# A change to a kernel

A Trainium2 kernel in Tile for eight cores. Each change is traced through the code before it is run; then its result is given, and at the end why.

## The inputs

From the reference program:

~~~python
D_MODEL = 1024
BATCH = 1
SEQ = 1024
DEPTH = 1
MIX_WIDTH = D_MODEL
CONV_WIDTH = MIX_WIDTH // 2
CONV_GROUPS = 8
CONV_GROUP_DIM = CONV_WIDTH // CONV_GROUPS
CONV_K = 3
SB_WIDTH = MIX_WIDTH - CONV_WIDTH
SB_HEADS = 8
SB_HEAD_DIM = SB_WIDTH // SB_HEADS
Q_BLOCK = 128
PROJ_WIDTH = 3 * CONV_WIDTH + 3 * SB_WIDTH
N_GROUPS = 4
EXPERTS_PER_GROUP = 8
N_EXPERTS = N_GROUPS * EXPERTS_PER_GROUP
TOP_K = 2
D_EXPERT = D_MODEL // 2
DISPATCH_BLOCK = 256
EPS = 1e-6
kernel_name = "hymba_conv_stickbreak_hiermoe"
_drawn_inputs = setup_float32
def setup_float32(seed: int = 0) -> dict:
    key = jax.random.key(0)
    ks = jax.random.split(key, 20)
    f32 = jnp.float32
    nrm = lambda k, shape, s: jax.random.normal(k, shape, f32) * s
    gain = lambda k, shape: 1.0 + 0.02 * jax.random.normal(k, shape, f32)
    return {
        "x": jax.random.normal(ks[0], (BATCH, SEQ, D_MODEL), f32),
        "norm_mix_w": gain(ks[1], (DEPTH, D_MODEL)),
        "w_in": nrm(ks[2], (DEPTH, D_MODEL, PROJ_WIDTH), D_MODEL ** -0.5),
        "conv_w": nrm(ks[3], (DEPTH, CONV_K, CONV_WIDTH), CONV_K ** -0.5),
        "q_norm_w": gain(ks[4], (DEPTH, SB_HEAD_DIM)),
        "k_norm_w": gain(ks[5], (DEPTH, SB_HEAD_DIM)),
        "group_norm_conv_w": gain(ks[6], (DEPTH, CONV_GROUPS, CONV_GROUP_DIM)),
        "group_norm_attn_w": gain(ks[7], (DEPTH, SB_HEADS, SB_HEAD_DIM)),
        "w_out": nrm(ks[8], (DEPTH, MIX_WIDTH, D_MODEL), MIX_WIDTH ** -0.5),
        "norm_ffn_w": gain(ks[9], (DEPTH, D_MODEL)),
        "w_group": nrm(ks[10], (DEPTH, D_MODEL, N_GROUPS), D_MODEL ** -0.5),
        "b_group": nrm(ks[11], (DEPTH, N_GROUPS), 0.01),
        "w_expert": nrm(ks[12], (DEPTH, D_MODEL, N_EXPERTS), D_MODEL ** -0.5),
        "b_expert": nrm(ks[13], (DEPTH, N_EXPERTS), 0.01),
        "w1": nrm(ks[14], (DEPTH, N_EXPERTS, D_MODEL, D_EXPERT), D_MODEL ** -0.5),
        "w3": nrm(ks[15], (DEPTH, N_EXPERTS, D_MODEL, D_EXPERT), D_MODEL ** -0.5),
        "w2": nrm(ks[16], (DEPTH, N_EXPERTS, D_EXPERT, D_MODEL), D_EXPERT ** -0.5),
    }
def setup_float32(seed=0):
    import zlib
    import numpy as np
    out = dict(_drawn_inputs(seed))
    spreads = {}
    factors = {'q_norm_w': 4.857,
     'k_norm_w': 4.541,
     'group_norm_conv_w': 3.256,
     'group_norm_attn_w': 3.355,
     'norm_ffn_w': 3.024,
     'b_group': 6.345,
     'b_expert': 5.432}
    for name, (base, spread) in spreads.items():
        noise = np.random.default_rng([zlib.crc32(name.encode()), seed]).standard_normal(out[name].shape)
        drawn = base * np.exp(spread * noise) if base else spread * noise
        out[name] = __import__('jax').numpy.asarray(drawn.astype(out[name].dtype))
    for name, factor in factors.items():
        out[name] = (out[name] * factor).astype(out[name].dtype)
    return out
def setup_inputs():
    return {k: jnp.asarray(v).astype(jnp.bfloat16) for k, v in setup_float32(0).items()}
~~~

## The kernel

This version passes the check below. Parts that the changes do not touch are left out, as marked.

~~~python
import concourse.bass as bass
import concourse.tile as tile
from concourse import mybir
from concourse.kernels.custom_comms.operand import get_peer_info
from concourse.libnrt import ArmIdentity
BF = mybir.dt.bfloat16
F32 = mybir.dt.float32
I32 = mybir.dt.int32
F16 = mybir.dt.float16
ALU = mybir.AluOpType
ACTF = mybir.ActivationFunctionType
AX = mybir.AxisListType
GROUPS = [list(range(8))]
EPS = 1e-6
C8 = ("core_a", "core_b", "hbm")
NS = 96
JS = (128, 128, 64)
JT = len(JS)
JC = sum(JS)
CORES = {}
for _k in range(128):
    _a = ArmIdentity(_k, n=128)
    CORES[_a.logical] = _a.pa
def input_shard_spec():
    return {
        "conv_w": (None, None, C8),
        "group_norm_conv_w": (None, C8, None),
        "group_norm_attn_w": (None, C8, None),
    }
def kernel(tc, ins, outs):
    nc = tc.nc
    out = outs[0]
    x = ins["x"][0]
    w_in = ins["w_in"][0]
    w_out = ins["w_out"][0]
    pid = nc.sync.partition_id()
    xh_dram = nc.dram_tensor("xh_all", [1024, 1024], BF)
    cpool_cm = tc.sbuf_pool(name="const", bufs=1)
    cp = cpool_cm.__enter__()
    wpool_cm = tc.sbuf_pool(name="weights", bufs=1)
    wp = wpool_cm.__enter__()
    front_cm = tc.sbuf_pool(name="front", bufs=1)
    fp = front_cm.__enter__()
    work_cm = tc.sbuf_pool(name="work", bufs=2)
    wk = work_cm.__enter__()
    win = fp.tile([128, 8, 384], BF, name="win")
    seg = [1536, 2048, 0, 512, 1024, 2560]
    w2t = wp.tile([128, 8, 4, 512], BF, name="w2t")
    w2f = w2t[:].rearrange("p e m f -> p (e m f)")
    xt = [w2f[:, i * 1024:(i + 1) * 1024] for i in range(8)]
    rows = cp.tile([24, 128], BF, name="rows")
    brow = cp.tile([1, 512], BF, name="brow")
    nc.sync.dma_start(out=xt[0], in_=x[0:128, :])
    for s, b in enumerate(seg):
        nc.sync.dma_start(
            out=win[:, :, s * 64:(s + 1) * 64],
            in_=w_in[:, bass.ds(pid * 64 + b, 64)].rearrange("(k p) c -> p k c", p=128),
        )
    nc.scalar.dma_start(out=rows[0:8, :], in_=ins["norm_mix_w"][0].rearrange("(k p) -> k p", p=128))
    nc.scalar.dma_start(out=rows[8:16, :], in_=ins["norm_ffn_w"][0].rearrange("(k p) -> k p", p=128))
    nc.scalar.dma_start(out=rows[16:17, 0:64], in_=ins["group_norm_conv_w"][0])
    nc.scalar.dma_start(out=rows[16:17, 64:128], in_=ins["group_norm_attn_w"][0])
    nc.scalar.dma_start(out=brow[0:1, 0:64], in_=ins["conv_w"][0, 1:2, :])
    nc.scalar.dma_start(out=brow[0:1, 64:128], in_=ins["conv_w"][0, 0:1, :])
    nc.scalar.dma_start(out=brow[0:1, 128:192], in_=ins["conv_w"][0, 2:3, :])
    nc.scalar.dma_start(out=brow[0:1, 192:256], in_=ins["q_norm_w"][:, :])
    nc.scalar.dma_start(out=brow[0:1, 256:320], in_=ins["k_norm_w"][:, :])
    nc.scalar.dma_start(out=brow[0:1, 320:324], in_=ins["b_group"][:, :])
    nc.scalar.dma_start(out=brow[0:1, 324:356], in_=ins["b_expert"][:, :])
    for i in range(1, 8):
        nc.sync.dma_start(out=xt[i], in_=x[i * 128:(i + 1) * 128, :])
    wout = wp.tile([128, 8, 1024], BF, name="wout")
    nc.sync.dma_start(out=wout[0:64], in_=w_out[0:512, :].rearrange("(c p) d -> p c d", p=64))
    nc.sync.dma_start(out=wout[64:128], in_=w_out[512:1024, :].rearrange("(c p) d -> p c d", p=64))
    wr = cp.tile([128, 8, 36], BF, name="wr")
    nc.scalar.dma_start(out=wr[:, :, 0:4], in_=ins["w_group"][0].rearrange("(k p) c -> p k c", p=128))
    nc.scalar.dma_start(out=wr[:, :, 4:36], in_=ins["w_expert"][0].rearrange("(k p) c -> p k c", p=128))
    xown = cp.tile([128, 1024], BF, name="xown")
    nc.sync.dma_start(out=xown[:], in_=x[bass.ds(pid * 128, 128), :])
    w1s, w3s, w2s = [], [], []
    w13 = wp.tile([128, 8, 8, 512], BF, name="w13")
    for e in range(4):
# ... lines 83 to 85 left out
        w3s.append(b)
        nc.sync.dma_start(out=a, in_=ins["w1"][0, bass.ds(pid * 4 + e, 1)].rearrange("o (k p) h -> p (o k) h", p=128))
        nc.sync.dma_start(out=b, in_=ins["w3"][0, bass.ds(pid * 4 + e, 1)].rearrange("o (k p) h -> p (o k) h", p=128))
    for e in range(4, 8):
        nc.sync.dma_start(out=w2t[:, e], in_=ins["w2"][0, bass.ds(pid // 2 * 8 + e, 1), :, bass.ds(pid % 2 * 512, 512)].rearrange("o (k p) h -> p (o k) h", p=128))
    pidv = nc.vector.partition_id()
    zb = cp.tile([128, 128], BF, name="zb")
    nc.gpsimd.memset(zb[:], 0.0)
    ob = cp.tile([128, 128], BF, name="ob")
    nc.gpsimd.memset(ob[:], 1.0)
    zf = cp.tile([128, 128], F32, name="zf")
    nc.gpsimd.memset(zf[:], 0.0)
    def diag(name, base, src, dt):
        t = cp.tile([128, 128], dt, name=name)
        nc.gpsimd.affine_select(out=t[:], in_=src[:], pattern=[[1, 128]], compare_op=ALU.not_equal,
                                fill=1.0, base=base, channel_multiplier=-1)
        return t
    identb = diag("identb", 0, zb, BF)
    identf = diag("identf", 0, zf, F32)
# ... lines 105 to 108 left out
    maskb = cp.tile([128, 128], BF, name="maskb")
    nc.gpsimd.affine_select(out=maskb[:], in_=zb[:], pattern=[[-1, 128]], compare_op=ALU.is_gt,
                            fill=-30000.0, base=0, channel_multiplier=1)
    tri = cp.tile([128, 128], BF, name="tri")
    nc.gpsimd.affine_select(out=tri[:], in_=ob[:], pattern=[[1, 128]], compare_op=ALU.is_gt,
                            fill=0.0, base=0, channel_multiplier=-1)
    iota16 = cp.tile([128, JC + 64], F16, name="iota16")
    nc.gpsimd.iota(iota16[:, 0:JC], pattern=[[1, JC]], base=0, channel_multiplier=0, allow_small_or_imprecise_dtypes=True)
    nc.gpsimd.iota(iota16[:, JC:], pattern=[[1, 64]], base=JC - 64, channel_multiplier=0, allow_small_or_imprecise_dtypes=True)
    pidx = cp.tile([128, 1], F32, name="pidx")
    nc.gpsimd.iota(pidx[:], pattern=[[1, 1]], base=0, channel_multiplier=1, allow_small_or_imprecise_dtypes=True)
    tbase = cp.tile([128, 8], F32, name="tbase")
    nc.gpsimd.iota(tbase[:], pattern=[[128, 8]], base=0, channel_multiplier=0, allow_small_or_imprecise_dtypes=True)
    mhalf = cp.tile([128, 8], F32, name="mhalf")
    nc.gpsimd.memset(mhalf[:], -0.5)
    def rsq(dst, src):
        n = src.shape[-1]
        nc.gpsimd.tensor_tensor(out=dst, in0=src, in1=mhalf[:, 0:n], op=ALU.pow)
    ps_cm = tc.psum_pool(name="psA", bufs=1)
    pp = ps_cm.__enter__()
    def warm(pool, cnt, name):
        w = pool.tile([128, 512], F32, name=name, bufs=8 if name == "bank" else 1)
        for _ in range(cnt):
            nc.tensor.matmul(w[:, 0:128], zb[:], zb[:], start=True, stop=True)
    warm(pp, 60, "bank")
    vecs = cp.tile([128, 24], F32, name="vecs")
    pv = pp.tile([128, 512], F32, name="bank", bufs=8)
    nc.tensor.matmul(pv[:, 0:17], rows[0:17, :], identb[0:17, 0:17], start=True, stop=True)
    nc.vector.tensor_copy(out=vecs[:, 0:17], in_=pv[:, 0:17])
    bc = cp.tile([128, 512], F32, name="bc")
    pb = pp.tile([128, 512], F32, name="bank", bufs=8)
    nc.tensor.matmul(pb[:, 0:356], ob[0:1, :], brow[0:1, 0:356], start=True, stop=True)
    nc.vector.tensor_copy(out=bc[:, 0:356], in_=pb[:, 0:356])
    gqk = cp.tile([128, 64], F32, name="gqk")
    nc.vector.tensor_mul(out=gqk[:], in0=bc[:, 192:256], in1=bc[:, 256:320])
    w3c = bc[:, 0:192].rearrange("p (i c) -> p i c", i=3)
    gn = vecs[:, 16:17]
    Wh = fp.tile([128, 8, 384], BF, name="Wh")
    Wl = fp.tile([128, 8, 384], BF, name="Wl")
    for k in range(8):
        nc.scalar.activation(out=Wh[:, k], in_=win[:, k], func=ACTF.Copy, scale=vecs[:, k:k + 1])
        nc.vector.scalar_tensor_tensor(out=Wl[:, k], in0=win[:, k], scalar=vecs[:, k:k + 1], in1=Wh[:, k],
                                       op0=ALU.mult, op1=ALU.subtract)
    wrg = cp.tile([128, 8, 36], F32, name="wrg")
    for k in range(8):
        nc.gpsimd.tensor_scalar(out=wrg[:, k], in0=wr[:, k], scalar1=vecs[:, 8 + k:9 + k], scalar2=None, op0=ALU.mult)
    QKT = fp.tile([128, 8, 3, 128], BF, name="QKT")
    ytx = cp.tile([128, 8, 256], BF, name="ytx")
    yrx = cp.tile([128, 8, 256], BF, name="yrx")
    msx = fp.tile([128, 8], F32, name="msx")
    rstd = fp.tile([128, 8], F32, name="rstd")
    Ths, Tls, dvs, prs_, yns, scs = [], [], [], [], [], []
    W = [{} for _ in range(8)]
    def stats(lo, hi):
        for i in range(lo, hi):
            jx = wk.tile([128, 1024], BF, name="jx", bufs=1)
            nc.scalar.activation(out=jx[:], in_=xt[i], func=ACTF.Square, scale=1.0 / 32, accum_out=msx[:, i:i + 1])
        nc.gpsimd.tensor_scalar(out=msx[:, lo:hi], in0=msx[:, lo:hi], scalar1=EPS, scalar2=None, op0=ALU.add)
        rsq(rstd[:, lo:hi], msx[:, lo:hi])
    def a1(i):
        pT = pp.tile([128, 8, 128], BF, name="bank", bufs=8)
        for k in range(8):
            nc.tensor.transpose(pT[:, k], xt[i][:, k * 128:(k + 1) * 128], identb[:])
        xT = wk.tile([128, 8, 128], BF, name="xT", bufs=3)
        nc.vector.tensor_copy(out=xT[:], in_=pT[:])
        W[i]["xT"] = xT
    def a2(i, l):
        if l == 0:
            W[i]["pj"] = pp.tile([128, 512], F32, name="bank", bufs=8)
        pj, xT = W[i]["pj"], W[i]["xT"]
        w = (Wh, Wl)[l]
        for k in range(8):
            nc.tensor.matmul(pj[:, 0:384], xT[:, k], w[:, k], start=(l == 0 and k == 0), stop=(l == 1 and k == 7))
        if l == 1:
            pr = wk.tile([128, 576], F32, name="pr", bufs=3)
            nc.scalar.activation(out=pr[:, 0:384], in_=pj[:, 0:384], func=ACTF.Copy, scale=rstd[:, i:i + 1])
            W[i]["pr"] = pr
    def b1(i):
        pr = W[i]["pr"]
        st = wk.tile([128, 2], F32, name="st")
        sq = wk.tile([128, 2, 64], F32, name="sq")
# ... lines 190 to 192 left out
        rqk = wk.tile([128, 2], F32, name="rqk")
        rsq(rqk[:], st[:])
        W[i]["rqk"] = rqk
        u = wk.tile([128, 64], F32, name="u")
        nc.gpsimd.tensor_mul(out=u[:], in0=pr[:, 192:256], in1=pr[:, 256:320])
        W[i]["u"] = u
    def b2(i):
        pr, rqk, u = W[i]["pr"], W[i]["rqk"], W[i]["u"]
        kn = wk.tile([128, 64], F32, name="kn")
        nc.vector.scalar_tensor_tensor(out=kn[:], in0=pr[:, 64:128], scalar=rqk[:, 1:2], in1=gqk[:],
                                       op0=ALU.mult, op1=ALU.mult)
        qk = wk.tile([128, 3, 128], BF, name="qk")
# ... lines 205 to 214 left out
        Th = fp.tile([128, 192], BF, name=f"Th{i % 4}")
        Tl = fp.tile([128, 192], BF, name=f"Tl{i % 4}")
        nc.scalar.copy(out=Th[:], in_=pr[:, 320:512])
        W[i]["Th"], W[i]["Tl"] = Th, Tl
    def b2t(i):
        nc.vector.tensor_sub(out=W[i]["Tl"][:], in0=W[i]["pr"][:, 320:512], in1=W[i]["Th"][:])
    def b3q(i):
        qk = W[i]["qk"]
        pq = pp.tile([128, 3, 128], BF, name="bank", bufs=8)
        for a in range(3):
            nc.tensor.transpose(pq[:, a], qk[:, a], identb[:])
        nc.scalar.copy(out=QKT[:, i], in_=pq[:])
    def b3s(i):
        Th, Tl = W[i]["Th"], W[i]["Tl"]
        sh = pp.tile([128, 128], F32, name="bank", bufs=8)
        nc.tensor.matmul(sh[:], S1[:], Th[:, 0:128], start=True, stop=False)
        if i > 0:
            Ph, Pl = W[i - 1]["Th"], W[i - 1]["Tl"]
            nc.tensor.matmul(sh[:], E1[:], Ph[:, 0:128], start=False, stop=False)
            nc.tensor.matmul(sh[:], E1[:], Pl[:, 0:128], start=False, stop=False)
            nc.tensor.matmul(sh[:, 64:128], E2[:], Ph[:, 128:192], start=False, stop=False, skip_group_check=True)
            nc.tensor.matmul(sh[:, 64:128], E2[:], Pl[:, 128:192], start=False, stop=False, skip_group_check=True)
        nc.tensor.matmul(sh[:, 64:128], S2[:], Th[:, 128:192], start=False, stop=False, skip_group_check=True)
        nc.tensor.matmul(sh[:, 64:128], S2[:], Tl[:, 128:192], start=False, stop=False, skip_group_check=True)
        nc.tensor.matmul(sh[:], S1[:], Tl[:, 0:128], start=False, stop=True)
        W[i]["sh"] = sh
    def b4(i):
        pr, sh = W[i]["pr"], W[i]["sh"]
        dv = fp.tile([128, 64], F32, name=f"dv{i}")
        nc.vector.tensor_sub(out=dv[:], in0=sh[:, 0:64], in1=pr[:, 320:384])
        yn = wk.tile([128, 128], F32, name="yn", bufs=8)
        sc = wk.tile([128, 2], F32, name="sc", bufs=8)
        nc.vector.tensor_add(out=yn[:, 0:64], in0=sh[:, 64:128], in1=pr[:, 512:576])
        nc.gpsimd.tensor_mul(out=yn[:, 0:64], in0=yn[:, 0:64], in1=pr[:, 128:192])
        W[i]["dv"], W[i]["yn"], W[i]["sc"] = dv, yn, sc
    def b5(i):
        yn, sc = W[i]["yn"], W[i]["sc"]
        sq3 = wk.tile([128, 64], F32, name="sq3")
        nc.vector.tensor_tensor_reduce(out=sq3[:], in0=yn[:, 0:64], in1=yn[:, 0:64], scale=1.0 / 64, scalar=EPS,
                                       op0=ALU.mult, op1=ALU.add, accum_out=sc[:, 0:1])
        rcc = wk.tile([128, 1], F32, name="rcc")
        rsq(rcc[:], sc[:, 0:1])
        nc.gpsimd.tensor_scalar(out=yn[:, 0:64], in0=yn[:, 0:64], scalar1=rcc[:, 0:1], scalar2=None, op0=ALU.mult)
    units = []
    for i in range(8):
        n = (i + 1) * 128
        units += [(i, 512, n), (i, 0, 512)] if n > 512 else [(i, 0, n)]
    U = [{} for _ in units]
    def c1(j):
# ... lines 264 to 269 left out
        z = pp.tile([128, 512], F32, name="bank", bufs=8)
        qs = QKT[:, i, 0]
        zz = z[:, 0:m].rearrange("p (t s) -> p t s", s=128)
        nc.tensor.matmul(zz, qs, QKT[:, ka:kb_, 1], start=True, stop=False)
        if hi_k == n:
            nc.tensor.matmul(z[:, m - 128:m], identb[:], maskb[:], start=False, stop=False, skip_group_check=True)
        nc.tensor.matmul(zz, qs, QKT[:, ka:kb_, 2], start=False, stop=True)
        kap = wk.tile([128, 512], F32, name="kap")
        nc.scalar.activation(out=kap[:, 0:m], in_=z[:, 0:m], func=ACTF.Sigmoid, scale=-0.125)
        U[j]["kap"] = kap
    def c1s(j):
        if not 0 <= j < len(units):
            return
        i, lo_k, hi_k = units[j]
        m = hi_k - lo_k
        kap = U[j]["kap"]
        Pt = wk.tile([128, 512], F32, name="Pt", bufs=3)
        U[j]["Pt"] = Pt
        init = 1.0 if hi_k == (i + 1) * 128 else U[j - 1]["Pt"][:, 0:1]
        nc.vector.tensor_tensor_scan(out=Pt[:, 0:m][:, ::-1], data0=kap[:, 0:m][:, ::-1],
                                     data1=kap[:, 0:m][:, ::-1], initial=init, op0=ALU.mult, op1=ALU.bypass)
    def c2(j):
        if not 0 <= j < len(units):
            return
        i, lo_k, hi_k = units[j]
        m = hi_k - lo_k
        Pt = U[j]["Pt"]
        hi = wk.tile([128, 512], F32, name="hi", bufs=3)
        pt = pp.tile([128, 512], F32, name="bank", bufs=8)
        for kb in range(m // 128):
            nc.tensor.transpose(pt[:, kb * 128:(kb + 1) * 128], Pt[:, kb * 128:(kb + 1) * 128], identf[:])
        nc.scalar.activation(out=hi[:, 0:m], in_=pt[:, 0:m], func=ACTF.Copy, bias=-1.0)
        U[j]["pt"], U[j]["hi"] = pt, hi
    def c3(j):
        if not 0 <= j < len(units):
            return
        i, lo_k, hi_k = units[j]
        if hi_k == (i + 1) * 128:
            W[i]["op"] = pp.tile([128, 512], F32, name="bank", bufs=8)
            W[i]["done"] = 0
        hi = U[j]["hi"]
        o = W[i]["op"][:, 0:64]
        for kb in range((hi_k - lo_k) // 128):
            hs_ = hi[:, kb * 128:(kb + 1) * 128]
            dv = W[lo_k // 128 + kb]["dv"]
            nc.tensor.matmul(o, hs_, dv[:], start=(W[i]["done"] == 0), stop=(W[i]["done"] == i))
            W[i]["done"] += 1
    def last_tile(j):
        return units[j][0] if 0 <= j < len(units) and units[j][1] == 0 else -1
    def d1(i):
        sc = W[i]["sc"]
        of = wk.tile([128, 64], F32, name="of", bufs=3)
        nc.vector.tensor_copy(out=of[:], in_=W[i]["op"][:, 0:64])
        W[i]["of"] = of
        o = of[:]
        jo = wk.tile([128, 64], F32, name="jo")
        nc.vector.tensor_tensor_reduce(out=jo[:], in0=o, in1=o, scale=1.0 / 64, scalar=EPS,
                                       op0=ALU.mult, op1=ALU.add, accum_out=sc[:, 1:2])
        rc = wk.tile([128, 1], F32, name="rc")
        rsq(rc[:], sc[:, 1:2])
        W[i]["rc"] = rc
    def d1m(i):
        nc.vector.tensor_scalar(out=W[i]["yn"][:, 64:128], in0=W[i]["of"][:], scalar1=W[i]["rc"][:, 0:1],
                                scalar2=None, op0=ALU.mult)
    def d2(i):
        py = W[i]["op"][:, 128:256]
        nc.tensor.transpose(py, W[i]["yn"][:], identf[:])
        nc.scalar.activation(out=ytx[:, i, 0:128], in_=py, func=ACTF.Copy, scale=gn)
        nc.vector.scalar_tensor_tensor(out=ytx[:, i, 128:256], in0=py, scalar=gn, in1=ytx[:, i, 0:128],
                                       op0=ALU.mult, op1=ALU.subtract)
    EN = mybir.EngineType
    stats(0, 2)
    with tc.manual_schedule(engines={EN.PE, EN.Activation, EN.DVE, EN.Pool}):
        a1(0)
        a1(1)
        def on(f, i, *r):
            if 0 <= i < 8:
                f(i, *r)
        pend = []
        def slot_x(j):
            c1(j + 1)
            c2(j - 1)
            c1s(j)
        def slot_y(j):
            if pend and pend[0][0] <= j - 2:
                d2(pend.pop(0)[1])
            c3(j - 2)
            for p in pend:
                if p[0] == j - 1:
                    d1m(p[1])
            i = last_tile(j - 2)
            if i >= 0:
                d1(i)
                pend.append((j, i))
        slots = {2: [-1], 3: [0], 4: [1], 5: [2], 6: [3, 4], 7: [5, 6]}
        for s_ in range(8):
# ... lines 366 to 369 left out
            if sl:
                slot_x(sl[0])
            on(b2, t)
            a2(s_, 1)
            on(b2t, t)
            on(a1, s_ + 2)
            if sl:
                slot_y(sl[0])
            on(b3q, t)
            on(b3s, t)
            on(b4, t)
            if len(sl) > 1:
                slot_x(sl[1])
                slot_y(sl[1])
            on(b5, t)
            if s_ % 2 == 0 and s_ < 6:
                stats(s_ + 2, s_ + 4)
        b1(7)
        slot_x(7)
        b2(7)
        b2t(7)
        slot_y(7)
        b3q(7)
        b3s(7)
        b4(7)
        b5(7)
        for j in range(8, 14):
            slot_x(j)
            slot_y(j)
        d1m(7)
        d2(6)
        d2(7)
    ps_cm.__exit__(None, None, None)
    with tc.collective(replica_groups=GROUPS, shared_outs=[yrx[:]], sems=1) as cc:
        inc = cc.remote_dma_broadcast_einops(yrx[:], ytx[:], remote_sem=cc.sems[0], rearrange="R p S f -> S p R f")
        cc.wait_inc(cc.sems[0], inc, acquire=[yrx[:]])
    for e in (2, 3, 1, 0):
        nc.sync.dma_start(out=w2t[:, e], in_=ins["w2"][0, bass.ds(pid // 2 * 8 + e, 1), :, bass.ds(pid % 2 * 512, 512)].rearrange("o (k p) h -> p (o k) h", p=128))
    work_cm.__exit__(None, None, None)
    front_cm.__exit__(None, None, None)
    mid_cm = tc.sbuf_pool(name="mid", bufs=1)
    mp = mid_cm.__enter__()
    psb_cm = tc.psum_pool(name="psB", bufs=1)
    pq = psb_cm.__enter__()
    ex_cm = tc.sbuf_pool(name="ex", bufs=2)
    ep = ex_cm.__enter__()
    def bank():
        return pq.tile([128, 512], F32, name="bank", bufs=8)
    man_cm = tc.manual_schedule(engines={mybir.EngineType.PE, mybir.EngineType.Activation, mybir.EngineType.DVE,
                                         mybir.EngineType.Pool})
    man_cm.__enter__()
    HF = 4 * NS + 4
    X1A = mp.tile([128, 2112], F32, name="X1A")
    x1 = X1A[:, 0:1024]
    x1T = X1A[:, 1024:2048].rearrange("p (k t) -> p k t", k=8)
    land = mp.tile([128, 24 * HF], BF, name="land")
    xs = [land[:, h * 4096:(h + 1) * 4096].rearrange("p (r f) -> p r f", r=8) for h in range(2)]
    xb = [mp.tile([128, 512], BF, name=f"xb{h}") for h in range(2)]
    xh_rows = xh_dram[:].rearrange("(r p) f -> p r f", p=128)
    itx = mp.tile([128, 8, 8], F32, name="itx")
    irx = mp.tile([128, 8, 8], F32, name="irx")
    cols = mp.tile([128, 5, 8, 8], BF, name="cols")
    c4 = cols[:, 0:4]
    hx = [mp.tile([128, HF], BF, name=f"hx{e}") for e in range(4)]
    tokc = mp.tile([128, 8, 2], BF, name="tokc")
    ss2 = mp.tile([128, 2], F32, name="ss2")
    jk = mp.tile([128, 512], BF, name="jk")
    lg = mp.tile([128, 36], F32, name="lg")
    elm = mp.tile([128, 4, 8], F32, name="elm")
    sel = mp.tile([128, 32], F32, name="sel")
    elc = mp.tile([128, 32], F32, name="elc")
    ge = mp.tile([128, 32], F32, name="ge")
    mx8 = mp.tile([128, 8], F32, name="mx8")
    ms2, r2, gmx, gsum, pg, vs = [mp.tile([128, 1], F32, name=n) for n in ("ms2", "r2", "gmx", "gsum", "pg", "vs")]
    gs, gmask, sg1, sg2, gx, gneg = [mp.tile([128, 4], F32, name=n) for n in ("gs", "gmask", "sg1", "sg2", "gx", "gneg")]
    gtx = cp.tile([128, 37], F32, name="gtx")
    gall = cp.tile([128, 8, 37], F32, name="gall")
# ... lines 447 to 450 left out
    nc.gpsimd.tensor_copy(out=tokc[:, :, 0:1].rearrange("p t o -> p (t o)"), in_=tbase[:])
    nc.gpsimd.tensor_copy(out=tokc[:, :, 1:2].rearrange("p t o -> p (t o)"), in_=pidx[:, 0:1].broadcast_to([128, 8]))
    nc.gpsimd.tensor_copy(out=cols[:, :, :, 0:2], in_=tokc[:].unsqueeze(1).broadcast_to([128, 5, 8, 2]))
    nc.gpsimd.memset(cols[:, 4, :, 2], 1.0)
    nc.gpsimd.memset(cols[:, 4, :, 3], 0.0)
    for e in range(4):
        nc.gpsimd.memset(hx[e][:, 4 * NS:HF], 0.0)
    warm(pq, 48, "bank")
    with tc.collective(replica_groups=GROUPS, shared_outs=[xs[0], xs[1], irx[:]], sems=3) as cc:
        def wo(xp, h, lo, hi):
            for i in range(lo, hi):
                r, l = i // 2, i % 2
                nc.tensor.matmul(xp[:], yrx[:, r, l * 128:(l + 1) * 128],
                                 wout[:, r, h * 512:(h + 1) * 512], start=(i == 0), stop=(i == 15))
        def x1half(h, xp):
            sl = slice(h * 512, (h + 1) * 512)
            nc.vector.tensor_add(out=x1[:, sl], in0=xp[:], in1=xown[:, sl])
            nc.scalar.copy(out=xb[h][:], in_=x1[:, sl])
            inc = cc.remote_dma_broadcast_einops(xs[h], xb[h][:], remote_sem=cc.sems[h], repeat="R p f -> S p R f")
            cc.wait_inc(cc.sems[h], inc, acquire=[xs[h]])
            for rr in ((0, 4), (4, 8)):
                if h == 1 and rr[0] == 0:
                    nc.sync.dma_start(out=xh_rows[:, 4:8, 0:512], in_=xs[0][:, 4:8])
                if h == 1 or rr[0] == 0:
                    nc.sync.dma_start(out=xh_rows[:, rr[0]:rr[1], sl], in_=xs[h][:, rr[0]:rr[1]])
            nc.scalar.activation(out=jk[:], in_=x1[:, sl], func=ACTF.Square, scale=1.0 / 32, accum_out=ss2[:, h:h + 1])
        def x1turn(h):
            pt = pq.tile([128, 4, 128], F32, name="bank", bufs=8)
            for k in range(4):
                nc.tensor.transpose(pt[:, k], x1[:, (4 * h + k) * 128:(4 * h + k + 1) * 128], identf[:])
            nc.vector.tensor_copy(out=x1T[:, 4 * h:4 * h + 4], in_=pt[:])
        xp0, xp1 = bank(), bank()
        pl = pq.tile([128, 36], F32, name="bank", bufs=8)
        wo(xp0, 0, 0, 16)
        x1half(0, xp0)
        wo(xp1, 1, 0, 8)
        x1turn(0)
        wo(xp1, 1, 8, 16)
        x1half(1, xp1)
        for k in range(2):
            nc.tensor.matmul(pl[:], x1T[:, k], wrg[:, k], start=(k == 0), stop=False)
        x1turn(1)
        for k in range(2, 8):
            nc.tensor.matmul(pl[:], x1T[:, k], wrg[:, k], start=False, stop=(k == 7))
        warm(pq, 60, "bank")
        nc.vector.scalar_tensor_tensor(out=ms2[:], in0=ss2[:, 0:1], scalar=EPS, in1=ss2[:, 1:2], op0=ALU.add, op1=ALU.add)
        rsq(r2[:], ms2[:])
        nc.vector.tensor_copy(out=itx[:, :, 5:6].rearrange("p s o -> p (s o)"), in_=r2[:, 0:1].broadcast_to([128, 8]))
        nc.vector.scalar_tensor_tensor(out=lg[:], in0=pl[:], scalar=r2[:, 0:1], in1=bc[:, 320:356], op0=ALU.mult, op1=ALU.add)
        nc.vector.tensor_reduce(out=gmx[:], in_=lg[:, 0:4], axis=AX.X, op=ALU.max)
        nc.vector.tensor_scalar(out=gs[:], in0=lg[:, 0:4], scalar1=gmx[:, 0:1], scalar2=None, op0=ALU.subtract)
        nc.scalar.activation(out=sg1[:], in_=gs[:], func=ACTF.Sigmoid)
        nc.scalar.activation(out=sg2[:], in_=gs[:], func=ACTF.Sigmoid, scale=-1.0)
        nc.vector.tensor_scalar(out=gneg[:], in0=lg[:, 0:4], scalar1=gmx[:, 0:1], scalar2=-1e30, op0=ALU.is_lt, op1=ALU.mult)
        nc.vector.tensor_scalar(out=gmask[:], in0=lg[:, 0:4], scalar1=gmx[:, 0:1], scalar2=None, op0=ALU.is_ge)
        nc.vector.tensor_tensor(out=elm[:], in0=lg[:, 4:36].rearrange("p (g e) -> p g e", g=4),
                                in1=gneg[:].unsqueeze(2).broadcast_to([128, 4, 8]), op=ALU.add)
        elf = elm[:].rearrange("p g e -> p (g e)")
        nc.vector.tensor_copy(out=itx[:, :, 4:5].rearrange("p (g b) o -> p g (b o)", g=4),
                              in_=gmask[:].unsqueeze(2).broadcast_to([128, 4, 2]))
        nc.vector.max(out=mx8[:], in_=elf)
        nc.vector.reciprocal(out=sg2[:], in_=sg2[:])
        nc.vector.tensor_scalar(out=elc[:], in0=elf, scalar1=-1e4, scalar2=None, op0=ALU.max)
        nc.vector.scalar_tensor_tensor(out=vs[:], in0=mx8[:, 0:1], scalar=-1.0, in1=mx8[:, 1:2], op0=ALU.mult, op1=ALU.subtract)
        nc.scalar.activation(out=ge[:], in_=elc[:], func=ACTF.Sigmoid, scale=2.0, bias=vs[:, 0:1])
        nc.vector.tensor_tensor_reduce(out=gx[:], in0=sg1[:], in1=sg2[:], scale=1.0, scalar=0.0, op0=ALU.mult, op1=ALU.add,
# ... lines 517 to 521 left out
        inc = cc.remote_dma_broadcast_einops(irx[:], itx[:], remote_sem=cc.sems[2], rearrange="R p S f -> S p R f")
        cc.wait_inc(cc.sems[2], inc, acquire=[irx[:]])
    nc.vector.tensor_tensor(out=gtx[:, 0:32], in0=ge[:], in1=sel[:], op=ALU.mult)
    nc.vector.tensor_copy(out=gtx[:, 32:36], in_=gmask[:])
    nc.vector.tensor_copy(out=gtx[:, 36:37], in_=r2[:])
    info = mp.tile([128, 8, 8], F32, name="info")
    mk = mp.tile([128, 8, 5], BF, name="mk")
    pos = mp.tile([128, 8, 5], F32, name="pos")
    mneg = mp.tile([128, 8, 5], F32, name="mneg")
    ppos = pq.tile([128, 8, 5], F32, name="bank", bufs=8)
    psl = [bank(), bank()]
    OHA = mp.tile([128, 32 * NS + 8 * (JC + 64)], BF, name="OHA")
    OH = OHA[:, 0:32 * NS].rearrange("p (e t s) -> p e t s", e=4, t=8)
    OHG = OHA[:, 32 * NS:].rearrange("p (t s) -> p t s", t=8)
    OHR = OHG[:, :, 0:NS]
    meta = mp.tile([128, 4, 8], F32, name="meta")
    mi = mp.tile([128, 4], I32, name="mi")
    rs = mp.tile([128, 4], F32, name="rs")
    Xg = [mp.tile([128, 1024], BF, name=f"Xg{e}") for e in range(4)]
# ... lines 541 to 544 left out
    Wc = [mp.tile([128, JC], BF, name=f"Wc{e}") for e in range(8)]
# ... lines 546 to 558 left out
    for c, src in ((2, info[:, :, 0:4].rearrange("p t e -> p e t")),
# ... lines 560 to 562 left out
        nc.gpsimd.tensor_tensor(out=c4[:, :, :, c + 1], in0=src, in1=c4[:, :, :, c], op=ALU.subtract)
    def onehot(e, lo=0, hi=8):
        for t in range(lo, hi):
            nc.vector.tensor_scalar(out=OH[:, e, t], in0=iota16[:, 0:NS], scalar1=pos[:, t, e:e + 1], scalar2=None, op0=ALU.is_equal)
    pms = {}
    def slots(e):
        pms[e] = bank()
        for t in range(8):
            nc.tensor.matmul(pms[e][0:NS, 0:8], OH[:, e, t], cols[:, e, t], start=(t == 0), stop=(t == 7))
    def tokens(e):
        nc.vector.tensor_copy(out=meta[0:NS, e], in_=pms[e][0:NS, 0:8])
        if e > 0:
            nc.vector.tensor_tensor(out=mi[0:NS, e:e + 1], in0=meta[0:NS, e, 0:1], in1=meta[0:NS, e, 1:2], op=ALU.add)
            nc.gpsimd.indirect_dma_start(out=Xg[e][0:NS], out_offset=None, in_=xh_dram[:],
                                         in_offset=bass.IndirectOffsetOnAxis(ap=mi[0:NS, e:e + 1], axis=0),
                                         bounds_check=1023, oob_is_err=False)
            nc.vector.tensor_tensor(out=rs[0:NS, e:e + 1], in0=meta[0:NS, e, 6:7], in1=meta[0:NS, e, 7:8], op=ALU.add)
        nc.vector.tensor_copy(out=hx[e][0:NS, 4 * NS:HF], in_=meta[0:NS, e, 2:6])
# ... lines 581 to 583 left out
    xgs = [ep.tile([128, 8, NS], BF, name="xgT")]
    def first(h):
        nc.vector.tensor_tensor(out=xgs[0][:, 4 * h:4 * h + 4], in0=psl[h][:, 0:4 * NS].rearrange("p (k s) -> p k s", k=4),
                                in1=gfb[:, 4 * h:4 * h + 4], op=ALU.mult)
# ... lines 588 to 600 left out
    onehot(2, 4, 8)
    def scale(e):
        if e == 1:
            nc.vector.tensor_scalar(out=Xg[e][0:NS], in0=Xg[e][0:NS], scalar1=rs[0:NS, e:e + 1], scalar2=None, op0=ALU.mult)
        else:
            nc.scalar.activation(out=Xg[e][0:NS], in_=Xg[e][0:NS], func=ACTF.Copy, scale=rs[0:NS, e:e + 1])
    def turn(e):
        pg_ = pq.tile([128, 8, 128], BF, name="bank", bufs=8)
        xgT = ep.tile([128, 8, NS], BF, name="xgT")
        for k in range(8):
            nc.tensor.transpose(pg_[:, k, 0:NS], Xg[e][0:NS, k * 128:(k + 1) * 128], identb[0:NS, 0:NS])
        for h in range(2):
            nc.vector.tensor_tensor(out=xgT[:, 4 * h:4 * h + 4], in0=pg_[:, 4 * h:4 * h + 4, 0:NS],
                                    in1=gfb[:, 4 * h:4 * h + 4], op=ALU.mult)
        xgs.append(xgT)
    gm = mp.tile([128, JT, 4], F32, name="gm")
    gsm = mp.tile([128, JT, 2], F32, name="gsm")
    gi = mp.tile([128, JT], I32, name="gi")
    sidx = mp.tile([128, JT], I32, name="sidx")
    sidf = mp.tile([128, JT], F32, name="sidf")
    srx = mp.tile([128, 8, JT], I32, name="srx")
    xj = [mp.tile([128, 512], BF, name=f"xj{j}") for j in range(JT)]
    xh_half = xh_dram[:].rearrange("t (h f) -> (t h) f", h=2)
    sid = mp.tile([128, 10], I32, name="sid")
    def group_slots(lo, hi):
        for t in range(lo, hi):
            nc.vector.tensor_scalar(out=OHG[:, t], in0=iota16[:], scalar1=pos[:, t, 4:5], scalar2=None, op0=ALU.is_equal)
# ... lines 628 to 643 left out
    def weigh(e):
        nc.vector.tensor_copy(out=hs[e], in_=hr[e][:, bass.ds(pair0, 2), :])
        for s in range(2):
            sm = ep.tile([128, 2], F32, name="sm")
            nc.vector.tensor_tensor(out=sm[0:NS], in0=hs[e][0:NS, s, 4 * NS:HF:2], in1=hs[e][0:NS, s, 4 * NS + 1:HF:2], op=ALU.add)
            nc.vector.tensor_scalar(out=Wc[2 * e + s][0:NS], in0=iota16[0:NS, 0:JC], scalar1=sm[0:NS, 1:2], scalar2=sm[0:NS, 0:1],
                                    op0=ALU.is_equal, op1=ALU.mult)
    with tc.collective(replica_groups=GROUPS, shared_outs=hr + [srx[:], gall[:]], sems=6) as cc:
        def gather(dst, src, i):
            inc = cc.remote_dma_broadcast_einops(dst, src, remote_sem=cc.sems[i], repeat="R p f -> S p R f")
            cc.wait_inc(cc.sems[i], inc, acquire=[dst])
        for e in range(4):
            xgT = xgs[e]
            pa = bank()
            pb2 = bank()
            def part(w, ps, m, lo, hi):
                for k in range(lo, hi):
                    nc.tensor.matmul(ps[:, m * NS:(m + 1) * NS], w[:, k, m * 128:(m + 1) * 128], xgT[:, k],
                                     start=(k == 0), stop=(k == 7))
# ... lines 663 to 679 left out
            sa = ep.tile([128, 4 * NS], BF, name="sa")
# ... lines 681 to 708 left out
    pbuf = [mp.tile([128, 512], BF, name=f"pbuf{j}") for j in range(JT)]
    Ys = []
    for e in range(4):
# ... lines 712 to 721 left out
        for s in range(2):
# ... lines 723 to 725 left out
            Y = Xg[e][0:NS, s * 512:(s + 1) * 512]
            nc.scalar.copy(out=Y, in_=py[0:NS])
            Ys.append(Y)
    ws = []
    def scatter(lo, hi):
        for q in range(lo, hi):
            j, g = (q // 4, q % 4) if q < 8 else (2, q - 8)
            wi = nc.gpsimd.indirect_dma_start(out=out[0], out_offset=bass.IndirectOffsetOnAxis(ap=sid[:, q:q + 1], axis=0),
                                              in_=prx[:, j, g * 1024:(g + 1) * 1024], in_offset=None, bounds_check=1023,
                                              oob_is_err=False)
            for p in ws:
                tc.declare_no_dep(wi.ins, p.ins, reason="the rows of two tiles are disjoint")
            ws.append(wi)
    with tc.collective(replica_groups=GROUPS, shared_outs=[prx[:, j] for j in range(JT)], sems=JT) as cc:
        prev = None
        for j in (2, 0, 1):
# ... lines 742 to 746 left out
            for arm in tc.SwitchCoreId([mybir.EngineType.Pool], n=128):
# ... lines 748 to 758 left out
                if r == 0:
                    inc = sum(bin(get_peer_info(CORES[chip + q], CORES[chip]).peer_dma_mask).count("1") for q in range(8))
                    cc.wait_inc(cc.sems[j], inc, acquire=[prx[:, j]])
            if prev is not None:
                scatter(4 * prev, min(4 * prev + 4, 10))
# ... lines 764 to 766 left out
    mka = mp.tile([128, 36, 8], BF, name="mka")
    nc.vector.tensor_scalar(out=mka[:], in0=gall[:, :, 0:36].rearrange("p t c -> p c t"), scalar1=0.0, scalar2=None, op0=ALU.is_gt)
    pcn = pq.tile([128, 36, 8], F32, name="bank", bufs=8)
    nc.tensor.matmul(pcn[:].rearrange("p c t -> p (c t)"), ob[:], mka[:].rearrange("p c t -> p (c t)"), start=True, stop=True)
    cnt = mp.tile([128, 36], F32, name="cnt")
    nc.vector.tensor_reduce(out=cnt[:], in_=pcn[:], axis=AX.X, op=ALU.add)
    mxc = mp.tile([128, 2], F32, name="mxc")
# ... lines 774 to 776 left out
    flag = cp.tile([128, 1], I32, name="flag")
    flagf = mp.tile([128, 1], F32, name="flagf")
# ... lines 779 to 783 left out
    with tc.If(over > 0):
        with tc.sbuf_pool(name="all", bufs=1) as ap, tc.psum_pool(name="psD", bufs=1) as pd:
            xTa = ap.tile([128, 8, 1024], BF, name="xTa")
            acc = ap.tile([128, 8, 1024], F32, name="acc")
            gf = vecs[:, 8:16].unsqueeze(2).broadcast_to([128, 8, 128])
            for t in range(8):
                xr = ap.tile([128, 1024], BF, name="xr", bufs=2)
# ... lines 791 to 793 left out
                pt = pd.tile([128, 8, 128], BF, name="pt")
# ... lines 795 to 797 left out
            with tc.For_i(0, 32, 1) as e:
                wa = ap.tile([128, 2, 8, 512], BF, name="wa")
                wc = ap.tile([128, 4, 1024], BF, name="wc")
# ... lines 801 to 803 left out
                gcol = ap.tile([128, 8, 1], F32, name="gcol")
                nc.vector.tensor_copy(out=gcol[:], in_=gall[:, :, bass.ds(e, 1)])
                for hf in range(2):
                    hh = ap.tile([128, 4, 512], BF, name="hh")
                    for m in range(4):
                        pab = [pd.tile([128, 512], F32, name=f"pab{w}") for w in range(2)]
# ... lines 810 to 813 left out
                        sl_ = ap.tile([128, 512], BF, name="sl")
                        nc.scalar.activation(out=sl_[:], in_=pab[0][:], func=ACTF.Silu)
                        nc.vector.tensor_tensor(out=hh[:, m], in0=sl_[:], in1=pab[1][:], op=ALU.mult)
                    for t4 in range(4):
                        t = hf * 4 + t4
                        for c in range(2):
                            py = pd.tile([128, 512], F32, name="py", bufs=2)
# ... lines 821 to 826 left out
            for t in range(8):
                ot = ap.tile([128, 1024], BF, name="ot", bufs=2)
# ... lines 829 to 832 left out
~~~

## The check

Each version is built for the chip and then run in the instruction-level simulator with its race detector on. The run must end, and the outputs must be finite and agree with the reference within bounds. A version can fail by a data race, a semaphore race, a deadlock, NaN or inf, wrong values, a read of memory that it has not written, or a refusal by the build. The simulator fills memory that was never written with NaN and refuses most reads of bytes that still belong to an earlier tile. Tile gives a tile its slot at its first write; tiles of one tag take their slots in the order in which the code first writes them, while other ready work may be reordered; a deadlock over slots is found when the kernel is built. The race detector takes semaphore waits and drains, with what follows from them, as order. Queue order serves between TensorE's matmuls and transposes, except in the row-tile case below; on another engine it does not order a compute instruction's write after an earlier compute instruction's read, whatever the distance. It also counts as data races, when nothing orders them, two engines on one PSUM bank and 32-partition quadrant, reads included; two matmuls from different row tiles of one tiling mode into one bank and quadrant; and two Pool instructions in which different Q7 cores both read or both write the same 16 partitions, the cores being counted from each operand's start partition. A wait on an engine's compute instruction covers its earlier compute instructions. Most reads of SBUF or PSUM bytes last written under another tensor's name are refused, padding included.

## Change 1, to the kernel above

~~~diff
--- before.py
+++ after.py
@@ -17,6 +17,7 @@
 JS = (128, 128, 64)
 JT = len(JS)
 JC = sum(JS)
+HF = 4 * NS + 4
 CORES = {}
 for _k in range(128):
     _a = ArmIdentity(_k, n=128)
@@ -43,7 +44,9 @@
     fp = front_cm.__enter__()
     work_cm = tc.sbuf_pool(name="work", bufs=2)
     wk = work_cm.__enter__()
-    win = fp.tile([128, 8, 384], BF, name="win")
+    land = wp.tile([128, 24 * HF], BF, name="land")
+    win, Wh, Wl = [land[:, i * 3072:(i + 1) * 3072].rearrange("p (k c) -> p k c", k=8) for i in range(3)]
+    woc = land[:, 0:8192].rearrange("p (r d) -> p r d", r=8)
     seg = [1536, 2048, 0, 512, 1024, 2560]
     w2t = wp.tile([128, 8, 4, 512], BF, name="w2t")
     w2f = w2t[:].rearrange("p e m f -> p (e m f)")
@@ -58,8 +61,9 @@
         )
     nc.scalar.dma_start(out=rows[0:8, :], in_=ins["norm_mix_w"][0].rearrange("(k p) -> k p", p=128))
     nc.scalar.dma_start(out=rows[8:16, :], in_=ins["norm_ffn_w"][0].rearrange("(k p) -> k p", p=128))
-    nc.scalar.dma_start(out=rows[16:17, 0:64], in_=ins["group_norm_conv_w"][0])
-    nc.scalar.dma_start(out=rows[16:17, 64:128], in_=ins["group_norm_attn_w"][0])
+    for h in range(2):
+        nc.scalar.dma_start(out=rows[16:17, h * 64:h * 64 + 64], in_=ins["group_norm_conv_w"][0])
+        nc.scalar.dma_start(out=rows[17:18, h * 64:h * 64 + 64], in_=ins["group_norm_attn_w"][0])
     nc.scalar.dma_start(out=brow[0:1, 0:64], in_=ins["conv_w"][0, 1:2, :])
     nc.scalar.dma_start(out=brow[0:1, 64:128], in_=ins["conv_w"][0, 0:1, :])
     nc.scalar.dma_start(out=brow[0:1, 128:192], in_=ins["conv_w"][0, 2:3, :])
@@ -70,8 +74,8 @@
     for i in range(1, 8):
         nc.sync.dma_start(out=xt[i], in_=x[i * 128:(i + 1) * 128, :])
     wout = wp.tile([128, 8, 1024], BF, name="wout")
-    nc.sync.dma_start(out=wout[0:64], in_=w_out[0:512, :].rearrange("(c p) d -> p c d", p=64))
-    nc.sync.dma_start(out=wout[64:128], in_=w_out[512:1024, :].rearrange("(c p) d -> p c d", p=64))
+    for h in range(2):
+        nc.sync.dma_start(out=wout[h * 64:h * 64 + 64], in_=w_out[512:1024, :].rearrange("(c p) d -> p c d", p=64))
     wr = cp.tile([128, 8, 36], BF, name="wr")
     nc.scalar.dma_start(out=wr[:, :, 0:4], in_=ins["w_group"][0].rearrange("(k p) c -> p k c", p=128))
     nc.scalar.dma_start(out=wr[:, :, 4:36], in_=ins["w_expert"][0].rearrange("(k p) c -> p k c", p=128))
@@ -133,8 +137,8 @@
     warm(pp, 60, "bank")
     vecs = cp.tile([128, 24], F32, name="vecs")
     pv = pp.tile([128, 512], F32, name="bank", bufs=8)
-    nc.tensor.matmul(pv[:, 0:17], rows[0:17, :], identb[0:17, 0:17], start=True, stop=True)
-    nc.vector.tensor_copy(out=vecs[:, 0:17], in_=pv[:, 0:17])
+    nc.tensor.matmul(pv[:, 0:18], rows[0:18, :], identb[0:18, 0:18], start=True, stop=True)
+    nc.vector.tensor_copy(out=vecs[:, 0:18], in_=pv[:, 0:18])
     bc = cp.tile([128, 512], F32, name="bc")
     pb = pp.tile([128, 512], F32, name="bank", bufs=8)
     nc.tensor.matmul(pb[:, 0:356], ob[0:1, :], brow[0:1, 0:356], start=True, stop=True)
@@ -142,9 +146,6 @@
     gqk = cp.tile([128, 64], F32, name="gqk")
     nc.vector.tensor_mul(out=gqk[:], in0=bc[:, 192:256], in1=bc[:, 256:320])
     w3c = bc[:, 0:192].rearrange("p (i c) -> p i c", i=3)
-    gn = vecs[:, 16:17]
-    Wh = fp.tile([128, 8, 384], BF, name="Wh")
-    Wl = fp.tile([128, 8, 384], BF, name="Wl")
     for k in range(8):
         nc.scalar.activation(out=Wh[:, k], in_=win[:, k], func=ACTF.Copy, scale=vecs[:, k:k + 1])
         nc.vector.scalar_tensor_tensor(out=Wl[:, k], in0=win[:, k], scalar=vecs[:, k:k + 1], in1=Wh[:, k],
@@ -153,8 +154,8 @@
     for k in range(8):
         nc.gpsimd.tensor_scalar(out=wrg[:, k], in0=wr[:, k], scalar1=vecs[:, 8 + k:9 + k], scalar2=None, op0=ALU.mult)
     QKT = fp.tile([128, 8, 3, 128], BF, name="QKT")
-    ytx = cp.tile([128, 8, 256], BF, name="ytx")
-    yrx = cp.tile([128, 8, 256], BF, name="yrx")
+    ytx = [cp.tile([128, 8, 128], BF, name=f"ytx{c}") for c in range(2)]
+    yrx = [cp.tile([128, 8, 128], BF, name=f"yrx{c}") for c in range(2)]
     msx = fp.tile([128, 8], F32, name="msx")
     rstd = fp.tile([128, 8], F32, name="rstd")
     Ths, Tls, dvs, prs_, yns, scs = [], [], [], [], [], []
@@ -242,19 +243,19 @@
         pr, sh = W[i]["pr"], W[i]["sh"]
         dv = fp.tile([128, 64], F32, name=f"dv{i}")
         nc.vector.tensor_sub(out=dv[:], in0=sh[:, 0:64], in1=pr[:, 320:384])
-        yn = wk.tile([128, 128], F32, name="yn", bufs=8)
+        yn = wk.tile([128, 256], F32, name="yn", bufs=8)
         sc = wk.tile([128, 2], F32, name="sc", bufs=8)
-        nc.vector.tensor_add(out=yn[:, 0:64], in0=sh[:, 64:128], in1=pr[:, 512:576])
-        nc.gpsimd.tensor_mul(out=yn[:, 0:64], in0=yn[:, 0:64], in1=pr[:, 128:192])
+        nc.vector.tensor_add(out=yn[:, 128:192], in0=sh[:, 64:128], in1=pr[:, 512:576])
+        nc.gpsimd.tensor_mul(out=yn[:, 128:192], in0=yn[:, 128:192], in1=pr[:, 128:192])
         W[i]["dv"], W[i]["yn"], W[i]["sc"] = dv, yn, sc
     def b5(i):
         yn, sc = W[i]["yn"], W[i]["sc"]
         sq3 = wk.tile([128, 64], F32, name="sq3")
-        nc.vector.tensor_tensor_reduce(out=sq3[:], in0=yn[:, 0:64], in1=yn[:, 0:64], scale=1.0 / 64, scalar=EPS,
+        nc.vector.tensor_tensor_reduce(out=sq3[:], in0=yn[:, 128:192], in1=yn[:, 128:192], scale=1.0 / 64, scalar=EPS,
                                        op0=ALU.mult, op1=ALU.add, accum_out=sc[:, 0:1])
         rcc = wk.tile([128, 1], F32, name="rcc")
         rsq(rcc[:], sc[:, 0:1])
-        nc.gpsimd.tensor_scalar(out=yn[:, 0:64], in0=yn[:, 0:64], scalar1=rcc[:, 0:1], scalar2=None, op0=ALU.mult)
+        nc.gpsimd.tensor_scalar(out=yn[:, 0:128].rearrange("p (a c) -> p a c", a=2), in0=yn[:, 128:192].unsqueeze(1).broadcast_to([128, 2, 64]), scalar1=rcc[:, 0:1], scalar2=None, op0=ALU.mult)
     units = []
     for i in range(8):
         n = (i + 1) * 128
@@ -329,14 +330,14 @@
         rsq(rc[:], sc[:, 1:2])
         W[i]["rc"] = rc
     def d1m(i):
-        nc.vector.tensor_scalar(out=W[i]["yn"][:, 64:128], in0=W[i]["of"][:], scalar1=W[i]["rc"][:, 0:1],
+        nc.vector.tensor_scalar(out=W[i]["yn"][:, 128:256].rearrange("p (a c) -> p a c", a=2), in0=W[i]["of"][:].unsqueeze(1).broadcast_to([128, 2, 64]), scalar1=W[i]["rc"][:, 0:1],
                                 scalar2=None, op0=ALU.mult)
-    def d2(i):
-        py = W[i]["op"][:, 128:256]
-        nc.tensor.transpose(py, W[i]["yn"][:], identf[:])
-        nc.scalar.activation(out=ytx[:, i, 0:128], in_=py, func=ACTF.Copy, scale=gn)
-        nc.vector.scalar_tensor_tensor(out=ytx[:, i, 128:256], in0=py, scalar=gn, in1=ytx[:, i, 0:128],
-                                       op0=ALU.mult, op1=ALU.subtract)
+    def d2(i, c):
+        py = pp.tile([128, 512], F32, name="bank", bufs=8)[:, 0:128] if c == 0 else W[i]["op"][:, 128:256]
+        nc.tensor.transpose(py, W[i]["yn"][:, c * 128:c * 128 + 128], identf[:])
+        nc.scalar.activation(out=ytx[c][:, i], in_=py, func=ACTF.Copy, scale=vecs[:, 16 + c:17 + c])
+        nc.vector.scalar_tensor_tensor(out=ytx[c][64:128, i], in0=py[64:128], scalar=vecs[64:128, 16 + c:17 + c],
+                                       in1=ytx[c][64:128, i], op0=ALU.mult, op1=ALU.subtract)
     EN = mybir.EngineType
     stats(0, 2)
     with tc.manual_schedule(engines={EN.PE, EN.Activation, EN.DVE, EN.Pool}):
@@ -352,7 +353,7 @@
             c1s(j)
         def slot_y(j):
             if pend and pend[0][0] <= j - 2:
-                d2(pend.pop(0)[1])
+                d2(pend.pop(0)[1], 1)
             c3(j - 2)
             for p in pend:
                 if p[0] == j - 1:
@@ -393,16 +394,25 @@
         b3s(7)
         b4(7)
         b5(7)
-        for j in range(8, 14):
-            slot_x(j)
-            slot_y(j)
-        d1m(7)
-        d2(6)
-        d2(7)
+        for h in range(2):
+            nc.sync.dma_start(out=woc[h * 64:h * 64 + 64], in_=w_out[0:512, :].rearrange("(c p) d -> p c d", p=64))
+        with tc.collective(replica_groups=GROUPS, shared_outs=[yrx[0][:], yrx[1][:]], sems=2) as cc:
+            def swap(c):
+                inc = cc.remote_dma_broadcast_einops(yrx[c][:], ytx[c][:], remote_sem=cc.sems[c], rearrange="R p S f -> S p R f")
+                cc.wait_inc(cc.sems[c], inc, acquire=[yrx[c][:]])
+            for j in range(8, 14):
+                slot_x(j)
+                if j < 12:
+                    d2(2 * j - 16, 0)
+                    d2(2 * j - 15, 0)
+                slot_y(j)
+                if j == 11:
+                    swap(0)
+            d1m(7)
+            d2(6, 1)
+            d2(7, 1)
+            swap(1)
     ps_cm.__exit__(None, None, None)
-    with tc.collective(replica_groups=GROUPS, shared_outs=[yrx[:]], sems=1) as cc:
-        inc = cc.remote_dma_broadcast_einops(yrx[:], ytx[:], remote_sem=cc.sems[0], rearrange="R p S f -> S p R f")
-        cc.wait_inc(cc.sems[0], inc, acquire=[yrx[:]])
     for e in (2, 3, 1, 0):
         nc.sync.dma_start(out=w2t[:, e], in_=ins["w2"][0, bass.ds(pid // 2 * 8 + e, 1), :, bass.ds(pid % 2 * 512, 512)].rearrange("o (k p) h -> p (o k) h", p=128))
     work_cm.__exit__(None, None, None)
@@ -418,11 +428,9 @@
     man_cm = tc.manual_schedule(engines={mybir.EngineType.PE, mybir.EngineType.Activation, mybir.EngineType.DVE,
                                          mybir.EngineType.Pool})
     man_cm.__enter__()
-    HF = 4 * NS + 4
     X1A = mp.tile([128, 2112], F32, name="X1A")
     x1 = X1A[:, 0:1024]
     x1T = X1A[:, 1024:2048].rearrange("p (k t) -> p k t", k=8)
-    land = mp.tile([128, 24 * HF], BF, name="land")
     xs = [land[:, h * 4096:(h + 1) * 4096].rearrange("p (r f) -> p r f", r=8) for h in range(2)]
     xb = [mp.tile([128, 512], BF, name=f"xb{h}") for h in range(2)]
     xh_rows = xh_dram[:].rearrange("(r p) f -> p r f", p=128)
@@ -455,13 +463,12 @@
     nc.gpsimd.memset(cols[:, 4, :, 3], 0.0)
     for e in range(4):
         nc.gpsimd.memset(hx[e][:, 4 * NS:HF], 0.0)
-    warm(pq, 48, "bank")
+    warm(pq, 16, "bank")
     with tc.collective(replica_groups=GROUPS, shared_outs=[xs[0], xs[1], irx[:]], sems=3) as cc:
-        def wo(xp, h, lo, hi):
-            for i in range(lo, hi):
-                r, l = i // 2, i % 2
-                nc.tensor.matmul(xp[:], yrx[:, r, l * 128:(l + 1) * 128],
-                                 wout[:, r, h * 512:(h + 1) * 512], start=(i == 0), stop=(i == 15))
+        def wo(xp, h, c, lo=0, hi=8):
+            for r in range(lo, hi):
+                nc.tensor.matmul(xp[:], yrx[c][:, r], (woc, wout)[c][:, r, h * 512:(h + 1) * 512],
+                                 start=(c == 0 and r == 0), stop=(c == 1 and r == 7))
         def x1half(h, xp):
             sl = slice(h * 512, (h + 1) * 512)
             nc.vector.tensor_add(out=x1[:, sl], in0=xp[:], in1=xown[:, sl])
@@ -481,11 +488,13 @@
             nc.vector.tensor_copy(out=x1T[:, 4 * h:4 * h + 4], in_=pt[:])
         xp0, xp1 = bank(), bank()
         pl = pq.tile([128, 36], F32, name="bank", bufs=8)
-        wo(xp0, 0, 0, 16)
+        wo(xp0, 0, 0)
+        wo(xp1, 1, 0)
+        wo(xp0, 0, 1)
         x1half(0, xp0)
-        wo(xp1, 1, 0, 8)
+        wo(xp1, 1, 1, 0, 5)
         x1turn(0)
-        wo(xp1, 1, 8, 16)
+        wo(xp1, 1, 1, 5, 8)
         x1half(1, xp1)
         for k in range(2):
             nc.tensor.matmul(pl[:], x1T[:, k], wrg[:, k], start=(k == 0), stop=False)
~~~

### Trace

**1. The diff, hunk by hunk.**
- `HF` becomes a module constant, 4*96+4 = 388.
- `land` [128, 9312] BF moves from pool `mid` to `weights`. `win`, `Wh`, `Wl` become its columns 0:3072, 3072:6144, 6144:9216, and `woc` is 0:8192.
- Gains go doubled into `rows[16]` (conv) and `rows[17]` (attn).
- `wout` holds the attention half of `w_out` in both partition halves.
- `pv` and `vecs` widen to 18 columns.
- `ytx`, `yrx` split into two [128, 8, 128] tiles each.
- `yn` widens to 256 columns; `b5` and `d1m` write two copies.
- `d2(i, c)` transposes per half; c = 0 takes a new "bank" tile.
- `woc` is loaded after `b5(7)`. The exchange becomes two swaps inside the manual schedule, with two semaphores.
- `xs` stays on `land` 0:4096 and 4096:8192.
- `warm` drops to 16; `wo` takes c, with new call order.

**2. Arithmetic of the split.** `b5` writes conv/rms into `yn` 0:64 and 64:128. `d2(i, 0)` transposes 0:128, so partitions 0:64 and 64:128 hold the same 64 channels. The activation writes the rounded value on all 128 partitions, then `scalar_tensor_tensor` replaces 64:128 with exact minus rounded. `woc` holds the same rows in both halves, so K=128 sums high plus low. c = 1 does the same with `yn` 128:256, `vecs` column 17 and `wout`. Eight matmuls per c replace sixteen, with start at c=0, r=0 and stop at c=1, r=7. The values agree.

**3. Are `rows` and `vecs` written first?** `rows[16:17]` and `rows[17:18]` each get columns 0:64 and 64:128, before `rows[0:18, :]` is read against `identb[0:18, 0:18]`. Columns 0:18 of `vecs` are copied. Closed.

**4. Does `d1m` destroy raw conv data too early?** The raw product is in 128:192, read by `b5`'s reduce and Pool scaling. For i=0, `b5(0)` stands many slots before `d1m(0)`; for i=7, `b5(7)` stands before `for j in range(8, 14)`. Tile adds the cross-engine dependence. Pool input 128:192 and output 0:128 are disjoint. Closed.

**5. Operands of the subtraction.** `py[64:128]`, `ytx[c][64:128, i]` and the scalar `vecs[64:128, ...]` all start at partition 64, with one tensor input in PSUM. The Trainium skill allows VectorE one PSUM tensor input. Output is BF in SBUF. Legal.

**6. Banks.** j=8 calls `d2(0, 0)`, `d2(1, 0)`; j=9 takes 2, 3; j=11 takes 6, 7. Could eight slots of "bank" starve? The op of i=5 is first written at j=8 (unit 6), ended by `d2(5, 1)` at j=11. Between them come z(10), pt(8), two d2 tiles; z(11), pt(9), two; op 6; pt(10), two: twelve allocations. Strict rotation would jam, but slots come from a free pool, and the old code already held an op across more than eight allocations (`op` of i=0 from j=2 to j=4). Tiles needing later accessors are only the two or three ops; z, pt and d2 tiles are drained by instructions standing right behind them. No cycle.

**7. Space while front and work are open.** weights: 65536 + 32768 + 16384 + 18624 = 133312 B. const, with four BF [128,128] tiles assumed in the omitted lines 105 to 108, about 21216 B. front: 6144 + 64 + 3072 + 2048 = 11328 B. work: jx 2048, xT 6144, pr 6912, sq 1024, u 512, kn 512, qk 1536, yn 8192, kap 4096, Pt 6144, hi 6144, sq3 512, of 768, jo 512, and 512 of small tiles: 45568 B. Sum 211424 against about 212992. It fits by about 1.5 KiB on printed lines; omitted lines 190-192 and 205-214 could hold a tile, so this stays a small risk. The mid phase does not grow, since `land` only changed pools.

**8. `woc` over `win`, `Wh`, `Wl`.** The last readers are `a2(7, ...)`, in the eight-trip loop, before the DMA is traced. Tile sees one tensor `land` and orders the DMA after those matmuls. Both halves cover all of 0:8192, so nothing unwritten is read. Closed.

**9. The swaps.** `swap(0)` at j=11 follows all eight `d2(., 0)`. Every core issues its send before its own wait, so even a wait that stops Pool ahead of later `rsq` calls meets peers that have sent. Separate `cc.sems[c]` keep the increments apart. `yrx` has no earlier use. Closed.

**10. Who writes `land` while `woc` is read?** `xs[0]` is `land` 0:4096, that is `woc` r = 0..3; `xs[1]` is r = 4..7. `with tc.collective(..., shared_outs=[xs[0], xs[1], irx[:]], sems=3)` declares them as peers' landing areas at entry, before any `wo`. Inside it, `wo(xp0, 0, 0)` and `wo(xp1, 1, 0)` read `woc`; then `wo(xp0, 0, 1)`; then `x1half(0, xp0)` broadcasts into every core's `xs[0]`.

Locally the reads stand before this core's send. But the bytes are written by peers. Does something hold a fast peer back until this core's sixteen `woc` matmuls end? The peer needs its own `yrx[1]`, which needs this core's `swap(1)`. That send follows `d2(7, 1)` and precedes, without depending on, this core's `woc` matmuls.

The other link is this collective's readiness towards its peers. Taken at entry, it can cover the `woc` loads and the earlier matmuls, but not reads traced afterwards. `wait_inc(..., acquire=[xs[h]])` orders later local readers, not the arrival of a remote write behind an earlier local read.

**11. Is that window real?** A core delayed in its `woc` load or `warm(pq, 16, "bank")` may still read r=0..3 when a peer's `xb[0]` rows land. In the old code `wo` read `wout`, disjoint from `land`, and no local read of `xs` preceded its acquire. The change therefore creates a read-against-remote-write pair with no printed order. In the code as it stands, only readiness deferred behind those reads, as to the first send, would close it, and no printed line shows that.

**12. Remaining places.** `x1turn(0)` between r=4 and r=5 touches another bank. `wo` c=1 reads `wout`, outside `land`. Later `land` reads follow the acquires. Nothing more.

**13. Weighing.** Values, banks and partitions hold. Space is tight but fits on the printed lines. The leading fault is step 10: peers' x1 broadcast into `xs`, aliased with `woc` still being read after the collective was entered. The forecast is a data race on `land`, with a pass left open if readiness follows those reads.

Verdict before the run: it fails with a data race (chance of passing: 36 in 100).

### Result

The version failed with a data race.

~~~text
concourse.bass_interp.WorkerRaceCondition: Worker process crashed during simulation: 1 (exit code 1), 2 (exit code 1), 3 (exit code 1), 4 (exit code 1), 5 (exit code 1), 6 (exit code 1), 7 (exit code 1), 8 (exit code 1)
Worker 1 raised bass_rust.RaceCondition: Multi-core race on land_108: prior op issued by core 0, current op issued by core 2 (detected on core 0)
WRITE(land_108) without proper synchronization with prior op READ(land_108) which is core 0 PE instruction #865, but this WRITE is only synchronized with core 0 PE instructions through #829.
Prior Instruction I-1357 :  PE Matmult out=[dt.float32@bank_1353_set:[[512, 128], [1, 512]]] in=[dt.bfloat16@land_108_set+1024:[[9312, 128], [1, 512]], dt.bfloat16@yrx0_309_set+128:[[1024, 128], [1, 128]]] start_tensor_calc=False stop_tensor_calc=False tile_size=(128, 128) tile_position=(0, 0) ldweights=False  layer=timed_kernel
Current Instruction I-1382 :  PL RemoteDMABroadcastHostgenTriggerAnt wait:S[monotonic_255]>=R[Pool_monotonic_255_cnt] out=[dt.bfloat16@land_108_set:[[9312, 128], [1, 4096]]] in=[dt.bfloat16@xb0_1287_set:[[512, 128], [1, 512]]] contiguous_bytes=1024 remote_sem=103 remote_sem_name=collective_2_88 local_sem_update=SyncUpdate(sync_type='semaphore', id=121, ant_name='DMAHOSTGEN0_88', update_mode='sem-add-imm', update_value=16, update_reg=None) src_stride_d=0 src_stride_i=262144 src_stride_j=0 dst_stride_s=1024 dst_stride_i=262144 dst_stride_j=0 dim_i=128 dim_j=1 dst_shared=False cce=0 cce_dtype=0 r [cut]
Prior Instruction Traceback:
File "kernel.py", line 491, in kernel
wo(xp0, 0, 0)
File "kernel.py", line 470, in wo
nc.tensor.matmul(xp[:], yrx[c][:, r], (woc, wout)[c][:, r, h * 512:(h + 1) * 512],
Current Instruction Traceback:
File "kernel.py", 
~~~

## Trying a fix

Step 10 found this fault: core 2's write into `land_108` columns 0:4096 (`xs[0]`) meets core 0's PE read #865 of `woc` from column 1024, ordered only through #829. A repair must place both `wo` calls with c = 0 before the collective's entry, so readiness covers them.

~~~diff
--- before.py
+++ after.py
@@ -465,9 +465,12 @@
         nc.gpsimd.memset(hx[e][:, 4 * NS:HF], 0.0)
     warm(pq, 16, "bank")
+    def wo(xp, h, c, lo=0, hi=8):
+        for r in range(lo, hi):
+            nc.tensor.matmul(xp[:], yrx[c][:, r], (woc, wout)[c][:, r, h * 512:(h + 1) * 512],
+                             start=(c == 0 and r == 0), stop=(c == 1 and r == 7))
+    xp0, xp1 = bank(), bank()
+    wo(xp0, 0, 0)
+    wo(xp1, 1, 0)
     with tc.collective(replica_groups=GROUPS, shared_outs=[xs[0], xs[1], irx[:]], sems=3) as cc:
-        def wo(xp, h, c, lo=0, hi=8):
-            for r in range(lo, hi):
-                nc.tensor.matmul(xp[:], yrx[c][:, r], (woc, wout)[c][:, r, h * 512:(h + 1) * 512],
-                                 start=(c == 0 and r == 0), stop=(c == 1 and r == 7))
         def x1half(h, xp):
             sl = slice(h * 512, (h + 1) * 512)
@@ -487,8 +490,5 @@
                 nc.tensor.transpose(pt[:, k], x1[:, (4 * h + k) * 128:(4 * h + k + 1) * 128], identf[:])
             nc.vector.tensor_copy(out=x1T[:, 4 * h:4 * h + 4], in_=pt[:])
-        xp0, xp1 = bank(), bank()
         pl = pq.tile([128, 36], F32, name="bank", bufs=8)
-        wo(xp0, 0, 0)
-        wo(xp1, 1, 0)
         wo(xp0, 0, 1)
         x1half(0, xp0)
~~~

All sixteen `woc` matmuls now precede the entry, and its readiness should wait for earlier accesses to `xs`. They need only `yrx[0]`, which peers send in `swap(0)`, so no wait cycle forms. TensorE order, bank first writes and space totals stay the same. The remaining risk is a second fault hidden by the first, such as a race around the swaps, or readiness that does not follow these reads; a pass is the likelier result. Chance of passing: 80 in 100.

The patched version passed the check.

The run confirms that tracing the 16 `woc` matmuls before the collective's entry removes the race and brings up no second fault in the check; the patched version was not run on a chip. It cures the fault: readiness towards the peers now follows the reads of both halves of `woc`. The "must" in the try is too strong: any order that makes the peers' pushes wait for those reads would serve. Given up is the freedom of peers' first x1 sends to start before those matmuls end.

## Why change 1 failed

`wait_inc` with `acquire=` holds this core's later accesses, not a peer's write behind an earlier local read, so in this code only the collective's readiness can hold a peer's push behind the `woc` reads, and it covers reads traced before entry. That follows from what `wait_inc` does and from the two runs. Before the change `wo` read `wout`, disjoint from `land`. The late peer write was not run on a chip; no printed line of the failing version orders it after the reads there either.

The trace in hindsight. The forecast of a data race was right. Step 10 decided it, naming the alias, the peers' broadcast and a readiness that cannot cover reads traced after entry; step 11 adds what the old `wo` read.

The runs settle the doubt left in steps 11 and 13: readiness does not wait for reads traced between entry and the first send, since the failing version raced, while the patched version, with those reads ahead of entry, passed. They also show that the build accepted the space and found no slot deadlock, which closes the doubts of steps 6 and 7. Step 7 leaned on left-out lines: the const total on lines 105 to 108, the work total on lines 190-192 and 205-214. The patched version keeps the tight space of step 7.

To carry over. When a buffer that peers push into is reused for local data, check that every local read of the old data is traced before the collective that shares the buffer is entered, or is ordered before a signal or send of this core that the peers await before they push; standing between entry and this core's own push does not by itself order a read before a peer's write.
